# A change to a kernel

A Trainium2 kernel in raw Bass. Each change is traced through the code before it is run; then its result is given, and at the end why.

## The inputs

From the reference program:

~~~python
D_MODEL = 2048
BATCH = 1
SEQ = 256
DEPTH = 2
W_CONV = D_MODEL // 2
HEAD_DIM = 64
N_Q_HEADS = (D_MODEL // 2) // HEAD_DIM
N_KV_HEADS = N_Q_HEADS // 4
GQA_GROUP = N_Q_HEADS // N_KV_HEADS
W_ATT = N_Q_HEADS * HEAD_DIM
W_KV = N_KV_HEADS * HEAD_DIM
W_MIX = W_CONV + W_ATT
IN_SPLITS = [W_CONV, W_CONV, W_CONV, W_ATT, W_KV, W_KV, W_ATT]
W_IN = sum(IN_SPLITS)
CONV_WIDTH = 31
CONV_PAD = CONV_WIDTH // 2
WINDOW = 128
BLK = 128
NUM_BUCKETS = 32
MAX_DISTANCE = 128
PLE_DIM = 256
EPS = 1e-6
NEG = -1e30
DEPTH_2 = 1
D_MIX = D_MODEL
RWKV_HEAD = 64
RWKV_WIDTH = D_MIX // 2
RWKV_HEADS = RWKV_WIDTH // RWKV_HEAD
DECAY_LORA = 64
AAA_LORA = 64
GATE_LORA = 160
GN_EPS = 64e-5
QK_NOPE = 128
QK_ROPE = 64
V_HEAD = 128
MLA_WIDTH = D_MIX - RWKV_WIDTH
MLA_HEADS = MLA_WIDTH // V_HEAD
Q_LORA = 512
KV_LORA = 512
ROPE_THETA = 10000.0
Q_BLOCK = 128
D_FF = 5632
CONV_W = 3
NORM_EPS = 1e-6
NEG_INF = -1e30
D_IN = sum(IN_SPLITS_2)
_drawn_inputs = setup_inputs
def setup_inputs(seed=0):
    out = dict(first_inputs(seed))
    for name, value in second_inputs(seed + 1).items():
        if name != "x":
            out[name + "_2"] = value
    return out
def setup_inputs(seed=0):
    import zlib
    import numpy as np
    out = dict(_drawn_inputs(seed))
    spreads = {}
    factors = {'norm_g': 4.811,
     'conv_b': 3.686,
     'cln_g': 6.134,
     'cln_b': 7.198,
     'sink': 8.0,
     'pe_g': 3.612,
     'rwkv_w2_2': 32.399,
     'rwkv_k_k_2': 15.575,
     'rwkv_gn_w_2': 11.149,
     'rwkv_gn_b_2': 31.183,
     'mla_q_norm_g_2': 8.0,
     'mla_kv_norm_g_2': 5.586,
     'ffn_conv_b_2': 19.193,
     'rwkv_k_a_2': 3.38,
     'ffn_norm_g_2': 5.172}
    for name, (base, spread) in spreads.items():
        noise = np.random.default_rng([zlib.crc32(name.encode()), seed]).standard_normal(out[name].shape)
        drawn = base * np.exp(spread * noise) if base else spread * noise
        out[name] = jnp.asarray(drawn.astype(out[name].dtype))
    for name, factor in factors.items():
        out[name] = (out[name] * factor).astype(out[name].dtype)
    return out
~~~

## The kernel

This version passes the check below. Parts that the changes do not touch are left out, as marked.

~~~python
import numpy as np
from contextlib import ExitStack
import concourse.bass as bass
from concourse import mybir
F32 = mybir.dt.float32
F32R = mybir.dt.float32r
I32 = mybir.dt.int32
ALU = mybir.AluOpType
ACT = mybir.ActivationFunctionType
AX = mybir.AxisListType
P = 128
D = 2048
T = 256
KB = D // P
DEPTH = 2
HEADS, KV_HEADS, DH = 16, 4, 64
TAPS, PAD = 31, 15
BUCKETS, MAX_DIST, WINDOW = 32, 128, 128
# ... lines 19 to 22 left out
EPS = 1e-6
BAND = 384
RING, LEAD = 4, 2
MLA_H, NOPE, ROPE, VH = 8, 128, 64, 128
# ... lines 27 to 29 left out
CH = 32
NCH = T // CH
GN_EPS = 64e-5
# ... lines 33 to 48 left out
    at = 0
# ... lines 50 to 60 left out
class Sig:
    def __init__(self, ctx, nc, name):
        self.sem = ctx.enter_context(nc.semaphore(name))
# ... lines 64 to 68 left out
    def ahead(self, n):
        now = Sig.__new__(Sig)
        now.sem, now.base = self.sem, self.base
        self.base += n
        return now
# ... lines 74 to 88 left out
        self.sig, self.n, self.i, self.per, self.eng = sig, 0, 0, 0, None
# ... lines 90 to 101 left out
        self.i, self.per = i, per
# ... lines 103 to 106 left out
def program(nc, xT, pT, weights, params, sinks, rel_bias, lora, positions, consts, onehot, band_mask, masks, inv_freq, table, chunk_mats, out):
    ctx = ExitStack()
    with ctx:
# ... lines 110 to 133 left out
        sq = place("sq", [P, T])
# ... lines 135 to 140 left out
        small = place("small", [P, 8])
# ... lines 142 to 146 left out
        ps = ctx.enter_context(nc.psum_tensor("ps", [P, 8, 512], F32))
# ... lines 148 to 157 left out
        stat_mm, stat_ms, stat_rt, rs_done = (sig(n) for n in ("stat_mm", "stat_ms", "stat_rt", "rs_done"))
# ... lines 159 to 163 left out
        def spread(x, n, at=1):
# ... lines 165 to 171 left out
        def act_split(act, u0, j, i=0):
            v = u0 + j + LEAD
            act.wait_ge(raw_in[v % RING].sem, 16 * i + 16 * (v // RING + 1))
            act.activation(whi[:, v % RING, :], raw[:, v % RING, :], ACT.Copy).then_inc(hi_done.sem, 1)
# ... lines 176 to 192 left out
        def both_halves(pe, u, b, w0, op, k, start, stop):
            s = u % RING
            cross = ps[:, b, :], whi[:, s, w0:w0 + P], op[:, k, :]
            if not stop:
                pe.matmul(*cross, start=start, stop=False)
            mm = pe.matmul(ps[:, b, 0:T], wlo(s, w0, w0 + P), op[:, k, 0:T], start=False, stop=False)
            if stop:
                mm = pe.matmul(*cross, start=False, stop=True)
            return mm
        def act_cross(act, u0, j, i, b, read, bank=None):
            act.wait_ge(mm_done.sem, 4 * i + (u0 + j + 1))
            act.activation(crossed[:, b, :], ps[:, b if bank is None else bank, T:2 * T], ACT.Copy).then_inc(read.sem, 1)
# ... lines 205 to 224 left out
        def keep_running(pe, u, n, bank):
            s = u % RING
            for _ in range(n):
                pe.matmul(ps[:, bank, :], whi[:, s, 0:P], whi[:, s, 0:512], start=True, stop=True)
# ... lines 229 to 278 left out
        def prologue():
            block = Stage()
            @block.sync
            def _(sp):
# ... lines 283 to 289 left out
                for dst, src in ((ones[:, :], consts[1, :, :]), (ident[:, :], consts[0, :, :]), (head_ones[:, :], consts[2, :, :]),
                                 (sink_b[:, :], sinks.to_broadcast([P, DEPTH * HEADS])),
                                 (rb[:, :], rel_bias), (oh[:, :], onehot), (bm[:, :], band_mask.to_broadcast([HEADS, 512]))):
                    sp.dma_start(dst, src).then_inc(loaded.sem, 16)
                load_unit(sp, 3)
            @block.scalar
            def _(act):
                def high(q):
                    act.wait_ge(*x_in[q](16))
                    for k in range(4 * q, 4 * q + 4):
                        act.activation(opnd[1][:, k, 0:T], hT[:, k, :], ACT.Copy, scale=par_of("norm_g", 0)[:, k:k + 1]).then_inc(hi_new.sem, 1)
                def split(v):
                    act.wait_ge(raw_in[v].sem, 16)
                    act.activation(whi[:, v, :], raw[:, v, :], ACT.Copy).then_inc(hi_done.sem, 1)
                act.wait_ge(ev_done.sem, 2)
                act.activation(small[:, 3:4], small[:, 0:1], ACT.Sqrt)
# ... lines 306 to 309 left out
                split(1)
                high(2)
                high(3)
                split(2)
                for q in range(4):
                    act.activation(quarters(sqs[0], q), quarters(hT, q), ACT.Square).then_inc(sq_in.sem, 1)
# ... lines 316 to 321 stand in the diff
                    v.wait_ge(hi_done.sem, u + 1)
                    v.tensor_tensor(wlo(u), raw[:, u, :], whi[:, u, :].bitcast(F32), ALU.subtract).then_inc(lo_done.sem, 1)
                split(0)
                for k in range(KB):
                    if k == KB // 2:
                        split(1)
# ... lines 328 to 337 left out
                v.tensor_tensor(ssq[:, :], total[:, 0, :], total[:, 1, :], ALU.add).then_inc(x_sum.sem, 1)
                link.end()
                v.wait_ge(*table_mm(1))
                v.tensor_tensor(tb[:, :], ps[0:HEADS, 2, :], bm[:, :], ALU.add).then_inc(table_sb.sem, 1)
            @block.gpsimd
            def _(pool):
# ... lines 344 to 362 stand in the diff
        SLOTS += [("q", 6), ("bz", 6), ("q", 7), ("bz", 7)] + [("az", c) for c in range(CB)]
        GATED = [m for m, (kind, n) in enumerate(SLOTS) if kind in ("glu", "bz", "az")]
        PAIRS = HEADS // 2
        taps_in_part = (8, 8, 8, 7)
        a_in = place("a_in", [P, T + 2 * PAD], at=arena)
# ... lines 368 to 378 left out
        v_tok = place("v_tok", [P, 2, KV_HEADS * DH], at=arena + 9992)
# ... lines 380 to 384 left out
        fr_counts = {"flip_in": 16, "p_in": 16, "p_hi": 1, "p_lo": 1, "gate": 24, "gated": 24, "conv": 1,
# ... lines 386 to 388 left out
                     "mean": 1, "centred": 1, "y_sq": 2, "var_mm": 2, "var": 1, "dev": 1, "inv": 1, "scaled": 1,
# ... lines 390 to 392 left out
        ml, wi, ch, no = {}, {}, {}, {}
# ... lines 394 to 402 left out
        def phase_front(l, u0, op, nxt, ready=None, summed=None):
# ... lines 404 to 407 left out
            stat = stat_here()
# ... lines 409 to 415 left out
            ahead = 1 if l == 0 else 0
# ... lines 417 to 424 left out
            def _(sp):
                def bias(h):
# ... lines 427 to 452 left out
            def _(act):
                def gate(m):
# ... lines 455 to 460 left out
                    act.activation(ps[:, 6, 0:T], src, ACT.Tanh, scale=0.5).then_inc(fr["gate"].sem, 1)
                def put_sink(h):
                    dst = sm[:, :, T:T + 1].rearrange("p (e q) o -> p e (q o)", e=2)
                    act.activation(dst, spread(sink[:, 2 * h:2 * h + 2], 2, 2), ACT.Copy).then_inc(fr["sink"].sem, 1)
                def exps(h):
                    s = st[:, h % 3, :]
                    act.wait_ge(*fr["top"](h + 1))
                    act.activation(s[:, 4:8], s[:, 0:4], ACT.Copy, scale=-1.0).then_inc(fr["neg"].sem, 1)
# ... lines 469 to 475 left out
                def probs(h):
# ... lines 477 to 479 left out
                    act.activation(probsT[:, :, :], ps[:, 2:4, :], ACT.Copy).then_inc(fr["probsT_read"].sem, 1)
                def high(h):
# ... lines 482 to 484 left out
                    act.activation(nxt[:, CB + h, 0:T], ps[:, 7, 0:T], ACT.Copy).then_inc(fr["hi"].sem, 1)
                def affine(f):
# ... lines 487 to 491 left out
                    act.activation(y, y_ln[:, f, :], ACT.Identity, scale=g[:, f:f + 1], bias=b[:, f:f + 1]).then_inc(fr["affine"].sem, 1)
                    act.wait_ge(*fr["affine"](f + 1))
                    act.activation(th[f % 2][:, 0:T], y, ACT.Tanh, scale=0.5).then_inc(fr["th"].sem, 1)
                def conv_high(f):
# ... lines 496 to 498 left out
                    act.activation(nxt[:, f, 0:T], ps[:, fin_bank[f % 2], T:2 * T], ACT.Copy).then_inc(fr["w_hi"].sem, 1)
# ... lines 500 to 502 left out
                for m in range(46):
# ... lines 504 to 511 left out
                    if m == 3:
                        act.wait_ge(*fr["p_in"](16))
                        act.activation(p_hl[:, :, 0:T], p_in[:, :, :], ACT.Copy).then_inc(fr["p_hi"].sem, 1)
                    if m == 7:
                        act.wait_ge(*fr["tok"](1))
                        act.activation(tok_s[:, :, :, :], ps[:, 2:4, :], ACT.Copy).then_inc(fr["tok_read"].sem, 1)
# ... lines 518 to 563 left out
            def _(v):
# ... lines 565 to 571 left out
                def evict(m):
# ... lines 573 to 586 left out
                    else:
                        dst = {"glu": t1[:, 0:T], "v": v_s[:, n % 2, :], "k": k_s[:, n % 2, :], "q": q_s[:, n % 2, :], "bz": bz_s[:, n % 3, :],
# ... lines 589 to 591 left out
                def gated(m):
# ... lines 593 to 595 left out
                    dst, src = {"glu": (a_in[:, PAD:PAD + T], t0[:, 0:T]), "bz": (bz_s[:, n % 3, :], bz_s[:, n % 3, :]), "az": (az[:, n, :], az[:, n, :])}[kind]
# ... lines 597 to 631 left out
                def normed(h):
# ... lines 633 to 639 left out
                    dst = o_norm[:, :, :].rearrange("p q (e d) -> p e q d", e=2)
# ... lines 641 to 650 left out
                def product(f):
                    bank = fin_bank[f % 2]
# ... lines 653 to 693 left out
                        v.tensor_scalar(t2[:, 0:T], ps[:, 5, T:2 * T], 1.0 / (CB * P), EPS, ALU.mult, ALU.add).then_inc(fr["var"].sem, 1)
# ... lines 695 to 731 left out
            def _(pe):
# ... lines 733 to 784 left out
                def mean():
# ... lines 786 to 788 left out
                    mm.then_inc(fr["mean"].sem, 1)
                for m in range(4 * ahead, 44):
# ... lines 791 to 801 left out
                    if m == 7:
# ... lines 803 to 806 left out
                        for j in range(KV_HEADS):
                            for t in range(2):
                                keys = tok_s[:, 1, 1 - t, DH * j:DH * j + DH]
                                for e in range(2):
                                    dst = ps[DH * e:DH * e + DH, 2 + j // 2, (j % 2) * T + t * P:(j % 2) * T + t * P + P]
# ... lines 812 to 869 left out
        def phase_residual(u0, op, nxt, gain=None, gated=False, per_block=1, kb=KB, e_gain=None, e_front=None, squares=0, ready=None, flip=0, wide=False, order=None, early=None):
            n_units = KB * per_block
            if e_gain is not None:
                e_gain = e_gain.rearrange("p (c o) -> p c o", o=1)
                stat = stat_here()
# ... lines 875 to 937 left out
            def _(v):
# ... lines 939 to 941 left out
                def body(j, i, m):
# ... lines 943 to 951 left out
                    if (j + 1) % per_block == 0:
# ... lines 953 to 962 left out
                        elif wide:
# ... lines 964 to 966 left out
                            v.memset(small[:, 1:2], 0.0).then_inc(ev_done.sem, per_block)
                            residual_step(v, link, c, t2[:, 0:T], nxt, gain, new, written, summed)
                        else:
                            v.wait_ge(mm_done.sem, 4 * i + (u + 1))
                            residual_step(v, link, c, ps[:, ((u + flip * per_block) // per_block) % 2, 0:T], nxt, gain, new, written, summed)
                            v.memset(small[:, 1:2], 0.0).then_inc(ev_done.sem, per_block)
# ... lines 973 to 1007 left out
            def _(pe):
                def body(j, i, m, within=None):
                    half = j % per_block
# ... lines 1011 to 1016 left out
                    pe_unit(pe, u0, j, i, op, kb=kb if per_block == 1 else KB, k0=half * KB, start=first, stop=final,
                            bank=((u0 + j) // per_block + flip) % 2, need=1 if flip and opening else per_block, ready=ready if opening else None, wide=wide, order=order if opening else None, within=within)
# ... lines 1019 to 1031 left out
        wa, g0, g1 = uS[:, 24, :], uS[:, 25, :], uS[:, 26, :]
# ... lines 1033 to 1067 left out
        ang = sq
        rs1 = place("rs1", [P, T], at=area + 23 * T)
        decay, cs, k_sq, k_inv, rk = t1, t2, t3, ssq, sq
        mx = {n: sig("mix_" + n) for n in ("lora_in", "mask_in", "prev", "got", "wa", "g", "lora_mm", "lora_t", "sqr", "cs", "exps", "sums", "top", "ln",
# ... lines 1072 to 1080 left out
            rest -= c
        parts.append(float(np.float32(rest)))
        up_blocks = (4, 2, 2, 4, 4, 4, 4)
        def phase_mix(u0, op, ready, summed):
            mu = par_of("mu").rearrange("p (c o) -> p c o", o=1)
            last = u0 + IN2_UNITS - 1
# ... lines 1087 to 1093 stand in the diff
            @stage.sync
            def _(sp):
                sp.dma_start(lora_wa[:, :], lora[:, 0, :]).then_inc(mx["lora_in"].sem, 16)
                sp.dma_start(msk[:, :, :], masks[:, 0:4, :]).then_inc(mx["mask_in"].sem, 16)
                sp.dma_start(eye2[:, :], masks[:, 5, 0:DH]).then_inc(mx["mask_in"].sem, 16)
                for j in range(IN2_UNITS + UP_UNITS):
# ... lines 1100 to 1117 left out
            def _(act):
                def lora_read(n):
# ... lines 1120 to 1125 left out
                    act.activation(a_gate[:, n, :], ps[:, 7, 0:T], ACT.Tanh, scale=0.5, bias=cols[:, 8 + n:9 + n]).then_inc(mx["lora_t"].sem, 1)
                    act.wait_ge(*mx["lora_t"](n + 1))
                    act.activation(k_mix[:, n % 2, :], a_gate[:, n, :], ACT.Identity, scale=cols[:, 16 + n:17 + n], bias=cols[:, 24 + n:25 + n])
                def key_square(n):
                    act.wait_ge(*mx["got"](4 + 3 * n))
                    if n:
                        act.wait_ge(*mx["sums"](n))
                    act.activation(k_sq[:, 0:T], k_[:, n, :], ACT.Square, scale=par_of("k_k")[:, n:n + 1]).then_inc(mx["sqr"].sem, 1)
                def decays(n):
# ... lines 1135 to 1138 left out
                    act.activation(e_neg[:, :], cs[:, 0:T], ACT.Exp, scale=-1.0).then_inc(mx["exps"].sem, 1)
                def key_scale(n):
                    act.wait_ge(*mx["top"](n + 1))
                    act.activation(k_inv[:, :], k_inv[:, :], ACT.Ln).then_inc(mx["ln"].sem, 1)
                    act.wait_ge(*mx["ln"](n + 1))
                    act.activation(k_inv[:, :], k_inv[:, :], ACT.Exp, scale=-0.5).then_inc(mx["inv"].sem, 1)
                def root(x):
                    act.wait_ge(*mx["lat_ms"](x + 1))
                    act.activation(rsm[:, :], rsm[:, :], ACT.Sqrt).then_inc(mx["lat_rt"].sem, 1)
                def highs(x):
                    for c in range(4):
                        act.wait_ge(*mx["lat_n"](4 * x + c + 1))
                        act.activation((c_kv, c_q)[x][:, c, 0:T], latent[:, 4 * x + c, :], ACT.Copy).then_inc(mx["lat_hi"].sem, 1)
                def evict_block(m, b):
                    n = sum(up_blocks[:m]) + b
                    act.wait_ge(*blk_mm(n + 1))
                    bank = 2 + n % 3
                    if m in (1, 2):
                        dst, src = vM[:, b, 512 * (m - 1):512 * m], ps[:, bank, :]
                    else:
                        dst = {0: kT, 3: kT, 4: qT, 5: qT, 6: qT}[m][:, {0: 0, 3: 4, 4: 8, 5: 0, 6: 4}[m] + b, :]
                        src = ps[:, bank, 0:T]
                    act.activation(dst, src, ACT.Copy).then_inc(blk_ev.sem, 1)
# ... lines 1162 to 1168 left out
                def swap_halves(a):
                    o = 32 * (a ^ 1)
                    if a >= 2:
                        act.activation(swapped[32 * a:32 * a + 32, 4, :], uS[o:o + 32, 26, :], ACT.Copy)
                    act.activation(swapped[32 * a:32 * a + 32, 0:4, :], qT[o:o + 32, 8:12, :], ACT.Copy).then_inc(mx["swap"].sem, 1)
                for j in range(IN2_UNITS):
# ... lines 1175 to 1181 stand in the diff
                        act.wait_ge(*mx["got"](1))
                        act.activation(wa[0:64, :], wa[0:64, :], ACT.Tanh).then_inc(mx["wa"].sem, 1)
                    if 3 <= j < SHIFTED:
                        if part == 0:
                            lora_read(n)
# ... lines 1187 to 1190 left out
                    if j == SHIFTED:
                        act.activation(g0, g0, ACT.Tanh, scale=0.5)
                        act.activation(g1[0:32, :], g1[0:32, :], ACT.Tanh, scale=0.5).then_inc(mx["g"].sem, 1)
# ... lines 1194 to 1197 left out
                    if j == 30:
                        act.wait_ge(*mx["inst_in"](16))
                        for x in range(2):
                            ins = act.activation(ps[:, 6 + x, :], inst[:, 512 * x:512 * x + 512], ACT.Copy)
# ... lines 1202 to 1218 left out
                act.activation(cosT[:, :], ang[:, :], ACT.Sin, scale=0.5).then_inc(mx["sincos"].sem, 1)
# ... lines 1220 to 1254 left out
            def _(v):
# ... lines 1256 to 1267 left out
                def both_roots():
                    v.wait_ge(*stat[0](1))
                    link(v.tensor_scalar(sq[:, :], ps[:, 7, 0:T], EPS / D, EPS * EPS, ALU.mult, ALU.add))
                    v.scalar_tensor_tensor(sq[:, :], ps[:, 7, T:2 * T], 1.0 / D, sq[:, :], ALU.mult, ALU.add).then_inc(stat[1].sem, 1)
                    v.tensor_scalar(rs1[:, :], ps[:, 7, 0:T], 1.0 / D, EPS, ALU.mult, ALU.add).then_inc(mx["ms1"].sem, 1)
                    v.wait_ge(*stat[2](1))
                    v.reciprocal(rs[:, :], sq[:, :]).then_inc(stat[3].sem, 1)
                    v.wait_ge(*stat[3](1))
# ... lines 1276 to 1297 left out
                def key_norm(n):
                    v.wait_ge(*mx["sums"](n + 1))
# ... lines 1300 to 1320 left out
                def lower_of(n):
# ... lines 1322 to 1324 left out
                    for c in range(4):
                        rows = slice(CH * c, CH * c + CH)
                        src = ps[rows, 4:6, 0:T].rearrange("p h (s t) -> p h s t", s=2)[:, :, :, CH * c:CH * c + CH]
                        dst = compact[rows, 4 * n:4 * n + 4, :].rearrange("p (s h) t -> p h s t", h=2)
# ... lines 1329 to 1331 left out
                def solve(a, b):
                    for t in range(a, b):
# ... lines 1334 to 1336 left out
                        dst = sol[:, 0:rows, t + 1:CH]
# ... lines 1338 to 1356 left out
                def lows(x):
                    for c in range(4):
                        v.wait_ge(*mx["lat_hi"](4 * x + c + 1))
                        dst = (c_kv, c_q)[x]
# ... lines 1361 to 1453 left out
            def _(pe):
# ... lines 1455 to 1471 left out
                    mm.then_inc(mx["sums"].sem, 1)
# ... lines 1473 to 1510 left out
                for m in range(UP_UNITS):
# ... lines 1512 to 1518 left out
                    for b in range(up_blocks[m]):
                        if n >= 3:
                            pe.wait_ge(*blk_ev(n - 2))
                        bank = 2 + n % 3
# ... lines 1523 to 1544 left out
        sums = ps[:, 2:6, :].rearrange("p b (c t) -> p (b c) t", c=2)
        rw_a, rw_v, rw_p = sig("rwkv_a"), sig("rwkv_v"), sig("rwkv_p")
# ... lines 1547 to 1549 left out
        def phase_mla(u_next, following):
            scale = (NOPE + ROPE) ** -0.5
# ... lines 1552 to 1563 left out
            def _(pe):
                def scores(h):
                    if h >= 3:
                        pe.wait_ge(*ml["biased"](h - 2))
                    for qb in range(2):
                        n = P + P * qb
                        dst = ps[:, 1 + h % 3, P * qb:P * qb + n]
# ... lines 1571 to 1597 left out
            def _(act):
# ... lines 1599 to 1604 left out
                for h in range(MLA_H):
# ... lines 1606 to 1610 left out
                    act.activation(pTm[:, h % 2, :, :], ps[:, 4 + h % 2, 0:3 * P].rearrange("p (x k) -> p x k", x=3), ACT.Copy).then_inc(ml["probsT_read"].sem, 1)
# ... lines 1612 to 1650 left out
        aq = place("aq", [P, 2, 2, P], at=stage0 + 768)
        scm = place("scm", [P, 2, 2, 3, P], at=second + 24 * T)
        def phase_within(u_next):
            items = [(pair, sc) for pair in range(RW_B) for sc in range(2)]
            stage = Stage()
            def transposed(pe, n):
                pair, sc = items[n]
                t = slice(sc * P, sc * P + P)
                if n:
                    pe.wait_ge(*wi["tok_read"](n))
                pe.wait_ge(*wi["ends"](pair + 1))
                for x, src in enumerate((kk[:, pair, t], v_[:, pair, t], chunk_ends[:, pair, sc, 0, :], chunk_ends[:, pair, sc, 1, :])):
                    mm = pe.transpose(ps[:, 2, x * P:x * P + P], src, ident[:, :])
                mm.then_inc(wi["tok"].sem, 1)
            def scores(pe, n):
                pair, sc = items[n]
                t = slice(sc * P, sc * P + P)
                if n:
                    pe.wait_ge(*wi["masked"](n))
# ... lines 1670 to 1673 left out
                mm.then_inc(wi["sc"].sem, 1)
            def masked(v, n):
                v.wait_ge(*wi["sc"](n + 1))
                if n >= 2:
                    v.wait_ge(*wi["ry"](n - 1))
                v.tensor_tensor(scm[:, n % 2, :, :, :], ps[:, 3:5, 0:3 * P].rearrange("p h (x t) -> p h x t", x=3), spread(msk[:, 1:4, :], 2),
                                ALU.mult).then_inc(wi["masked"].sem, 1)
            def first_products(pe):
# ... lines 1682 to 1684 left out
                pe.wait_ge(hi_done.sem, u_next + 1)
# ... lines 1686 to 1689 left out
            def _(pool):
                for pair in range(RW_B):
# ... lines 1692 to 1697 left out
                    ins.then_inc(wi["ends"].sem, 1)
# ... lines 1699 to 1701 left out
            def _(pe):
                pe.wait_ge(*mx["sol_in"](64))
                for n, (pair, sc) in enumerate(items):
# ... lines 1705 to 1707 left out
                    pe.wait_ge(*wi["masked"](n + 1))
                    pe.wait_ge(*wi["tok_read"](n + 1))
                    if n:
                        pe.wait_ge(*wi["ry_read"](n))
                    for h in range(2):
                        mm = pe.matmul(ps[:, 5, DH * h:DH * h + DH], scm[:, y, h, 1, :], tokV[:, y, DH * h:DH * h + DH], start=True, stop=True)
                    mm.then_inc(wi["G"].sem, 1)
# ... lines 1715 to 1718 left out
                    pe.wait_ge(*wi["G_read"](n + 1))
                    for h in range(2):
                        mm = pe.matmul(ps[:, 5, P + P * h:2 * P + P * h], lower[:, 4 * pair + 2 * sc + h, :], tokA[:, y, h, :], start=True, stop=True)
                    mm.then_inc(wi["aq"].sem, 1)
# ... lines 1723 to 1726 left out
                    pe.wait_ge(*wi["aq_read"](n + 1))
# ... lines 1728 to 1734 left out
                    mm.then_inc(wi["ry"].sem, 1)
                    for half in range(2):
                        if n:
                            pe.wait_ge(*wi["mn_read"](2 * n - 1 + half))
# ... lines 1739 to 1741 left out
                        for b, s, h in tiles:
                            pe.matmul(ps[head[h], b, 0:DH], aq[s, y, h, 0:DH], chunk_ends[s, pair, sc, 0, head[h]], start=True, stop=True)
                        for b, s, h in tiles:
                            pe.matmul(ps[head[h], b, DH:P], chunk_ends[s, pair, sc, 0, head[h]], aq[s, y, h, DH:P], start=True, stop=False)
                        for b, s, h in tiles:
                            mm = pe.matmul(ps[head[h], b, DH:P], chunk_ends[s, pair, sc, 1, head[h]], tokV[s, y, head[h]], start=False, stop=True)
                        mm.then_inc(wi["mn"].sem, 1)
                keep_running(pe, u_next, 8, 2)
            @stage.scalar
            def _(act):
                def tokens_read(n):
                    pair, sc = items[n]
                    y = n % 2
                    act.wait_ge(*wi["tok"](n + 1))
                    if n >= 2:
                        act.wait_ge(*wi["mn"](2 * (n - 1)))
                    act.activation(tokA[:, y, :, 0:DH], ps[:, 2, 0:P].rearrange("p (h d) -> p h d", h=2), ACT.Copy)
                    act.activation(tokV[:, y, :], ps[:, 2, P:2 * P], ACT.Copy)
                    act.activation(chunk_ends[:, pair, sc, :, :], ps[:, 2, 2 * P:4 * P].rearrange("p (x d) -> p x d", x=2), ACT.Copy).then_inc(wi["tok_read"].sem, 1)
                def step_out(n):
                    pair, sc = items[n]
                    act.wait_ge(*wi["mn_read"](2 * n + 2))
                    act.activation(step_n[:, pair, sc, :, :], held[:, :, :], ACT.Copy).then_inc(wi["held"].sem, 1)
                tokens_read(0)
                for n, (pair, sc) in enumerate(items):
                    y = n % 2
                    act.wait_ge(*wi["G"](n + 1))
# ... lines 1769 to 1778 stand in the diff
                for n, (pair, sc) in enumerate(items):
                    t = slice(sc * P, sc * P + P)
                    if n + 1 < len(items):
                        masked(v, n + 1)
                    v.wait_ge(*wi["ry"](n + 1))
                    v.tensor_tensor(r_[:, pair, t], ps[:, 5, 0:P], r_[:, pair, t], ALU.add)
                    v.tensor_copy(kk[:, pair, t], ps[:, 5, 3 * P:4 * P]).then_inc(wi["ry_read"].sem, 1)
                    if n:
                        v.wait_ge(*wi["held"](n))
                    for half in range(2):
                        v.wait_ge(*wi["mn"](2 * n + half + 1))
                        for c in (2 * half, 2 * half + 1):
                            v.scalar_tensor_tensor(step_m[:, pair, sc, c, :], eye2[:, :], pc[:, pair, 4 * sc + c:4 * sc + c + 1], ps[:, 6 * half + c % 2, 0:DH],
                                                   ALU.mult, ALU.add)
                            ins = v.tensor_copy(held[:, c, :], ps[:, 6 * half + c % 2, DH:P])
                        ins.then_inc(wi["mn_read"].sem, 1)
            return stage
        held = place("held", [P, 4, DH], at=word_rows)
        step_m = place("step_m", [P, RW_B, 2, 4, DH], at=area + 24 * T)
        step_n = place("step_n", [P, RW_B, 2, 4, DH], at=second + 8 * T)
        state = place("state", [P, 2, RW_B, DH], at=stage0)
        lora_g = place("lora_g", [P, 2, 1024], at=arena + 8 * T)
        gate_w = place("gate_w", [P, RW_B, T], at=area)
        early_bank = (6, 7, 0, 1)
        def early_products(pe, u0, n, ks, op):
            u = u0 + n
            pe.wait_ge(lo_done.sem, u + 1)
            for k in ks:
                both_halves(pe, u, early_bank[n], k * P, op, k, k == ks[0] and k != 8 or n >= 2 and k == 8, False)
        def phase_chain(u_next, op):
            gn_w, gn_b = par_of("gn_w"), par_of("gn_b")
            stage = Stage()
            @stage.sync
            def _(sp):
                sp.wait_ge(*wi["sc"](2 * RW_B))
                sp.dma_start(lora_g[:, :, :], lora[:, 1:3, :]).then_inc(no["lora"].sem, 16)
            @stage.gpsimd
            def _(pool):
                pool.wait_ge(*ch["state"](1))
                pool.wait_ge(*ch["mla_hi"](1))
                pool.tensor_tensor(op[:, 12:16, T:2 * T], y_mla[:, 4:8, :], op[:, 12:16, 0:T].bitcast(F32), ALU.subtract).then_inc(ch["mla_lo"].sem, 1)
                pool_split(pool, u_next, 0)
                pool_split(pool, u_next, 1)
                pool.wait_ge(*ch["mla_hi"](2))
# ... lines 1823 to 1828 stand in the diff
                act_split(act, u_next, 1)
                for x in range(RW_B // 2):
                    if x == RW_B // 2 - 1:
                        act.wait_ge(*ch["state"](NCH - 1))
                        act.activation(op[:, 8:12, 0:T], y_mla[:, 0:4, :], ACT.Copy).then_inc(ch["mla_hi"].sem, 1)
                    act.wait_ge(*ch["g"](x + 1))
                    for n in (2 * x, 2 * x + 1):
                        ins = act.activation(gate_w[:, n, :], ps[:, x % 2, (n % 2) * T:(n % 2) * T + T], ACT.Copy, scale=gn_w[:, n:n + 1])
                    ins.then_inc(ch["g_read"].sem, 1)
            @stage.tensor
            def _(pe):
                def gates(x):
                    if x == 0:
                        pe.wait_ge(*no["lora"](16))
# ... lines 1843 to 1852 stand in the diff
                    if c > 1:
                        pe.wait_ge(*ch["y_read"](c - 1))
                    for todo in ("next", "y"):
                        if todo == "next" and c == NCH - 1:
                            continue
                        for pair in range(RW_B):
                            for h in range(2):
                                r = slice(DH * h, DH * h + DH)
                                s = state[r, c % 2, pair, :]
                                if todo == "next":
                                    mm = pe.matmul(ps[r, 2 + h, pair * DH:pair * DH + DH], step_m[r, pair, c // 4, c % 4, :], s, start=True, stop=True)
                                else:
                                    mm = pe.matmul(ps[r, 4 + h, pair * CH:pair * CH + CH], s, r_[r, pair, c * CH:c * CH + CH], start=True, stop=True)
                        mm.then_inc(ch[todo].sem, 1)
                    if c == 1:
                        pe.wait_ge(*ch["mla_lo"](1))
                    if c <= 2:
                        early_products(pe, u_next, c - 1, range(12, 16), op)
# ... lines 1871 to 1873 left out
            def _(v):
                v.wait_ge(*wi["held"](2 * RW_B))
                v.tensor_copy(state[:, 1, :, :], step_n[:, :, 0, 0, :]).then_inc(ch["state"].sem, 1)
                for c in range(1, NCH):
                    if c < NCH - 1:
                        v.wait_ge(*ch["next"](c))
# ... lines 1880 to 1883 left out
                        ins.then_inc(ch["state"].sem, 1)
                    v.wait_ge(*ch["y"](c))
                    for h in range(2):
                        r = slice(DH * h, DH * h + DH)
                        dst = kk[r, :, c * CH:c * CH + CH]
                        ins = v.tensor_tensor(dst, ps[r, 4 + h, 0:T].rearrange("p (b t) -> p b t", b=RW_B), dst, ALU.add)
                    ins.then_inc(ch["y_read"].sem, 1)
                    if c >= 4:
                        x = c - 4
                        v.wait_ge(*ch["g_read"](x + 1))
                        for n in (2 * x, 2 * x + 1):
                            ins = v.scalar_tensor_tensor(bonus[:, n, :], bonus[:, n, :], gn_b[:, n:n + 1], ps[:, x % 2, (n % 2) * T:(n % 2) * T + T], ALU.add, ALU.mult)
                        ins.then_inc(ch["shift"].sem, 1)
            return stage
        def phase_norm(u_next, op):
            y, sq_, rstd = kk, uS[:, 0:8, :], uS[:, 16:24, :]
            stage = Stage()
            stage.written = lambda n: no["lo"]((n + 1) // 2)
            def half(x, h):
                return x[:, 4 * h:4 * h + 4, :]
            def pair_of(x, n):
                return x[:, 2 * n:2 * n + 2, :]
            @stage.tensor
            def _(pe):
                keep_running(pe, u_next, 4, 2)
# ... lines 1909 to 1934 stand in the diff
                for n in range(4):
                    act.wait_ge(*no["gated"](n + 1))
                    act.activation(pair_of(op, n)[:, :, 0:T], pair_of(gate_w, n), ACT.Copy).then_inc(no["hi"].sem, 1)
            @stage.vector
            def _(v):
                link = dve_chain.start(v)
# ... lines 1941 to 1949 stand in the diff
                    link(v.tensor_tensor(half(gate_w, h), half(y, h), half(gate_w, h), ALU.mult))
                def low_part(n):
                    v.wait_ge(*no["hi"](n + 1))
                    v.tensor_tensor(pair_of(op, n)[:, :, T:2 * T], pair_of(gate_w, n), pair_of(op, n)[:, :, 0:T].bitcast(F32), ALU.subtract).then_inc(no["lo"].sem, 1)
                for n in range(4):
                    v.wait_ge(*no["rstd"](n // 2 + 1))
                    link(v.tensor_tensor(pair_of(gate_w, n), pair_of(gate_w, n), pair_of(rstd, n), ALU.mult))
                    v.tensor_tensor(pair_of(gate_w, n), pair_of(gate_w, n), pair_of(bonus, n), ALU.add).then_inc(no["gated"].sem, 1)
# ... lines 1958 to 1964 left out
        def phase_ffn_up(u0, blocks, c0, op, ready=None, summed=None):
# ... lines 1966 to 1968 left out
            stat = stat_here() if ready is not None else None
            conv_done, tanh, written, read = ff_t.ahead(blocks), ff_a.ahead(blocks), hl_done.ahead(blocks), cross_read.ahead(n_units)
# ... lines 1971 to 1976 left out
            def _(act):
                def body(j, i, m):
# ... lines 1979 to 1982 left out
                    if j % 2:
                        act.wait_ge(conv_done.sem, conv_done.base + 2 * i + j // 2 + 1)
                        act.activation(t2[:, 0:T], t1[:, 0:T], ACT.Tanh, scale=0.5).then_inc(tanh.sem, 1)
                units(act, u0, n_units, body, head=4)
            @stage.vector
            def _(v):
                link = dve_chain.start(v)
                link(v.memset(t0[:, 0:2], 0.0))
                def body(j, i, m):
# ... lines 1992 to 1997 left out
                    v.tensor_tensor(sq[:, :], ps[:, u % 2, 0:T], crossed[:, u % 2, :], ALU.add).then_inc(ev_done.sem, 1)
# ... lines 1999 to 2024 left out
        def phase_out(summed, squared):
            parts = ((0, 1), (1, 2), (2, 4), (4, 8), (8, 12), (12, 16))
            stat, new = stat_here(), h_new.ahead(len(parts))
            stage = Stage()
            @stage.tensor
            def _(pe):
# ... lines 2031 to 2033 left out
                pe.matmul(ps[:, 7, 0:T], ones[:, :], sq[:, :], start=False, stop=True).then_inc(stat[0].sem, 1)
# ... lines 2035 to 2084 left out
def _buckets():
    rel = np.arange(512) - 255
    half = BUCKETS // 2
# ... lines 2088 to 2099 left out
def _lay_out(x):
    units = np.zeros((NU, P, UNIT), np.float32)
    at = 0
# ... lines 2103 to 2119 left out
    g1 = np.concatenate([hg[:, P:], np.zeros((D, 32), np.float32), kpe], axis=1)
# ... lines 2121 to 2154 left out
                      ("ff_b", "ffn_conv_b_2"), ("final_g2", "final_norm_g_2")):
        col(name, 0, vec(x[key]))
    col("ff_w", 0, x["ffn_conv_w_2"][0].reshape(3, FF_KB, P).transpose(2, 1, 0))
    mu = x["rwkv_mu_2"][0]
    mu = np.concatenate([mu[:3072], mu[3072:3072 + 256], mu[3328:3360], np.zeros(96, np.float32)])
# ... lines 2160 to 2166 stand in the diff
    consts[3] = np.eye(P)[::-1]
    consts[2, :DH, :DH] = consts[2, DH:, DH:] = 1.0
    onehot, band = _buckets()
    half = ROPE // 2
    inv = (np.float32(10000.0) ** (-np.arange(half, dtype=np.float32) / np.float32(half))).astype(np.float32)
    return {
# ... lines 2173 to 2175 left out
        "rel_bias": np.ascontiguousarray(x["rel_bias"]), "lora": lora,
        "positions": np.ascontiguousarray(x["positions_2"].reshape(1, T)), "consts": consts, "onehot": onehot, "band_mask": band,
        "masks": _masks(),
        "inv_freq": np.stack([np.tile(inv, 4), np.tile(np.repeat(np.float32([-1, 1]), half), 2)], 1),
# ... lines 2180 to 2183 left out
def _masks():
    s, t = np.arange(P)[:, None], np.arange(P)[None, :]
    same = s // CH == t // CH
# ... lines 2187 to 2192 left out
    m[:DH, 5, :DH] = m[DH:, 5, :DH] = np.eye(DH)
# ... lines 2194 to 2207 left out
~~~

## The check

Each version is built for the chip and then run in the instruction-level simulator with its race detector on. The run must end, and the outputs must be finite and agree with the reference within bounds. A version can fail by a data race, a semaphore race, a deadlock, NaN or inf, wrong values, a read of memory that it has not written, or a refusal by the build. The simulator fills memory that was never written with NaN and refuses most reads of bytes that still belong to an earlier tile. The race detector takes semaphore waits and drains, with what follows from them, as order. Queue order serves between TensorE's matmuls and transposes, except in the row-tile case below; on another engine it does not order a compute instruction's write after an earlier compute instruction's read, whatever the distance. It also counts as data races, when nothing orders them, two engines on one PSUM bank and 32-partition quadrant, reads included; two matmuls from different row tiles of one tiling mode into one bank and quadrant; and two Pool instructions in which different Q7 cores both read or both write the same 16 partitions, the cores being counted from each operand's start partition. A wait on an engine's compute instruction covers its earlier compute instructions. Most reads of SBUF or PSUM bytes last written under another tensor's name are refused, padding included.

## Change 1, to the kernel above

~~~diff
--- before.py
+++ after.py
@@ -316,6 +316,8 @@
                 split(3)
             @block.vector
             def _(v):
+                v.memset(small[:, 6:7], GN_EPS)
+                v.memset(small[:, 7:8], EPS)
                 v.memset(small[:, 0:1], 0.0).then_inc(ev_done.sem, 2)
                 g = par_of("norm_g", 0)
                 def split(u):
@@ -344,19 +346,17 @@
                 pool.memset(small[:, 2:3], 0.0).then_inc(sq_done.sem, 1)
             sq_done.passed(1)
             return block
-        def stat_here():
-            return [x.ahead(1) for x in (stat_mm, stat_ms, stat_rt, rs_done)]
+        def stat_here(mean=0):
+            return [x.ahead(n) for x, n in ((stat_mm, 1), (stat_ms, mean), (stat_rt, 1), (rs_done, 1))]
         def stat_pe(pe, stat, bank=7):
             pe.matmul(ps[:, bank, 0:T], ones[:, :], ssq[:, :], start=True, stop=True).then_inc(stat[0].sem, 1)
-        def stat_dve(v, stat, bank=7):
-            v.wait_ge(*stat[0](1))
-            v.tensor_scalar(sq[:, :], ps[:, bank, 0:T], 1.0 / D, EPS, ALU.mult, ALU.add).then_inc(stat[1].sem, 1)
+        def stat_dve(v, stat):
             v.wait_ge(*stat[2](1))
             v.reciprocal(rs[:, :], sq[:, :]).then_inc(stat[3].sem, 1)
             v.wait_ge(*stat[3](1))
-        def stat_act(act, stat):
-            act.wait_ge(*stat[1](1))
-            act.activation(sq[:, :], sq[:, :], ACT.Sqrt).then_inc(stat[2].sem, 1)
+        def stat_act(act, stat, bank=7):
+            act.wait_ge(*stat[0](1))
+            act.activation(sq[:, :], ps[:, bank, 0:T], ACT.Sqrt, scale=1.0 / D, bias=small[:, 7:8]).then_inc(stat[2].sem, 1)
         SLOTS = [("val", 0), ("glu", 0), ("v", 0), ("v", 1), ("k", 0), ("k", 1), ("val", 1), ("glu", 1)]
         for g in range(6):
             SLOTS += [("q", g), ("bz", g), ("val", g + 2), ("glu", g + 2)]
@@ -1087,7 +1087,7 @@
             lat_bank = ((last - 1) % 2, T)
             gains = [par_of("kv_g"), par_of("q_g")]
             inst_ps = ps[:, 6:8, :].rearrange("p b (s t) -> p (b s) t", t=CH)
-            stat = stat_here()
+            stat = stat_here(1)
             def bank_of(j):
                 return 4 if j == 2 else (u0 + j) % 2
             stage = Stage()
@@ -1175,7 +1175,8 @@
                     act_split(act, u0, j)
                     n, part = (j - 3) // 3, (j - 3) % 3
                     if j == 0:
-                        stat_act(act, stat)
+                        act.wait_ge(*stat[1](1))
+                        act.activation(sq[:, :], sq[:, :], ACT.Sqrt).then_inc(stat[2].sem, 1)
                         act.wait_ge(*mx["ms1"](1))
                         act.activation(rs1[:, :], rs1[:, :], ACT.Sqrt).then_inc(mx["rt1"].sem, 1)
                     if j == 1:
@@ -1769,10 +1770,10 @@
                     act.activation(tokA[:, y, :, DH:P], ps[:, 5, 0:P].rearrange("p (h d) -> p h d", h=2), ACT.Copy).then_inc(wi["G_read"].sem, 1)
                     if n:
                         step_out(n - 1)
+                    act.wait_ge(*wi["aq"](n + 1))
+                    act.activation(aq[:, y, :, :], ps[:, 5, P:3 * P].rearrange("p (h d) -> p h d", h=2), ACT.Copy).then_inc(wi["aq_read"].sem, 1)
                     if n + 1 < len(items):
                         tokens_read(n + 1)
-                    act.wait_ge(*wi["aq"](n + 1))
-                    act.activation(aq[:, y, :, :], ps[:, 5, P:3 * P].rearrange("p (h d) -> p h d", h=2), ACT.Copy).then_inc(wi["aq_read"].sem, 1)
                 step_out(len(items) - 1)
             @stage.vector
             def _(v):
@@ -1823,6 +1824,7 @@
                 pool.tensor_tensor(op[:, 8:12, T:2 * T], y_mla[:, 0:4, :], op[:, 8:12, 0:T].bitcast(F32), ALU.subtract).then_inc(ch["mla_lo"].sem, 1)
             @stage.scalar
             def _(act):
+                act.activation(g1[32:64, :], g1[0:32, :], ACT.Copy)
                 act.wait_ge(*wi["mn"](4 * RW_B))
                 act.activation(op[:, 12:16, 0:T], y_mla[:, 4:8, :], ACT.Copy).then_inc(ch["mla_hi"].sem, 1)
                 act_split(act, u_next, 0)
@@ -1843,10 +1845,12 @@
                     if x >= 2:
                         pe.wait_ge(*ch["g_read"](x - 1))
                         pe.wait_ge(*ch["shift"](x - 1))
-                    for n in (2 * x, 2 * x + 1):
-                        dst = ps[:, x % 2, (n % 2) * T:(n % 2) * T + T]
-                        pe.matmul(dst, lora_g[:, 0, n * P:n * P + P], g0, start=True, stop=False)
-                        mm = pe.matmul(dst, lora_g[0:32, 1, n * P:n * P + P], g1[0:32, :], start=False, stop=True)
+                    for y in range(2):
+                        n = 2 * x + y
+                        pe.matmul(ps[:, x % 2, y * T:y * T + T], lora_g[:, 0, n * P:n * P + P], g0, start=y == 0, stop=False)
+                    for y in range(2):
+                        n = 2 * x + y
+                        mm = pe.matmul(ps[:, x % 2, y * T:y * T + T], lora_g[32 * y:32 * y + 32, 1, n * P:n * P + P], g1[32 * y:32 * y + 32, :], start=False, stop=True)
                     mm.then_inc(ch["g"].sem, 1)
                 for c in range(1, NCH):
                     pe.wait_ge(*ch["state"](c))
@@ -1909,26 +1913,27 @@
                 pe.wait_ge(*ch["y_read"](NCH - 1))
                 for h in range(2):
                     head_sums(pe, y, h)
-                pe.wait_ge(*ch["mla_lo"](2))
-                early_products(pe, u_next, 0, range(8, 12), op)
+                keep_running(pe, u_next, 2, 6)
                 for h in range(2):
                     pe.wait_ge(*no["sq"](h + 1))
                     head_sums(pe, sq_, h)
+                pe.wait_ge(*ch["mla_lo"](2))
+                early_products(pe, u_next, 0, range(8, 12), op)
                 early_products(pe, u_next, 1, range(8, 12), op)
                 for n in (2, 3):
                     pe.wait_ge(*ch["g_read"](n + 1))
                     pe.wait_ge(*ch["shift"](n + 1))
                     early_products(pe, u_next, n, range(8, 16), op)
-                pe.wait_ge(*no["var"](2))
-                keep_running(pe, u_next, 5, 2)
+                pe.wait_ge(*no["ln"](2))
+                keep_running(pe, u_next, 2, 2)
             @stage.scalar
             def _(act):
                 for h in range(2):
                     act.wait_ge(*no["centred"](h + 1))
                     act.activation(half(sq_, h), half(y, h), ACT.Square).then_inc(no["sq"].sem, 1)
                 for h in range(2):
-                    act.wait_ge(*no["var"](h + 1))
-                    act.activation(half(rstd, h), half(rstd, h), ACT.Ln).then_inc(no["ln"].sem, 1)
+                    act.wait_ge(*rw_p(h + 3))
+                    act.activation(half(rstd, h), half(sums, h), ACT.Ln, scale=1.0 / DH, bias=small[:, 6:7]).then_inc(no["ln"].sem, 1)
                 for h in range(2):
                     act.wait_ge(*no["ln"](h + 1))
                     act.activation(half(rstd, h), half(rstd, h), ACT.Exp, scale=-0.5).then_inc(no["rstd"].sem, 1)
@@ -1941,9 +1946,6 @@
                 for h in range(2):
                     v.wait_ge(*rw_p(h + 1))
                     v.scalar_tensor_tensor(half(y, h), half(sums, h), -1.0 / DH, half(y, h), ALU.mult, ALU.add).then_inc(no["centred"].sem, 1)
-                for h in range(2):
-                    v.wait_ge(*rw_p(h + 3))
-                    v.tensor_scalar(half(rstd, h), half(sums, h), 1.0 / DH, GN_EPS, ALU.mult, ALU.add).then_inc(no["var"].sem, 1)
                 v.wait_ge(*ch["g_read"](RW_B // 2))
                 v.wait_ge(*no["centred"](2))
                 for h in range(2):
@@ -2160,7 +2162,7 @@
     col("mu", 0, vec(mu))
     lora = np.zeros((P, 3, 1024), np.float32)
     lora[0:64, 0], lora[64:128, 0] = x["rwkv_w2_2"][0], x["rwkv_a2_2"][0]
-    lora[:, 1], lora[0:32, 2] = x["rwkv_g2_2"][0][:P], x["rwkv_g2_2"][0][P:]
+    lora[:, 1], lora[0:32, 2], lora[32:64, 2] = x["rwkv_g2_2"][0][:P], x["rwkv_g2_2"][0][P:], x["rwkv_g2_2"][0][P:]
     consts = np.zeros((4, P, P), np.float32)
     consts[0] = np.eye(P)
     consts[1] = 1.0
~~~

### Trace

1. Hunks in order.
 - Prologue vector: memsets `small[:, 6:7]` and `small[:, 7:8]` with GN_EPS and EPS.
 - `stat_here`/`stat_dve`/`stat_act`: the Vector scale-and-eps goes; Scalar reads `ps[:, bank, 0:T]` (bank 7) with Sqrt and a bias from `small`; `stat_ms` advances by `mean`.
 - `phase_mix`: `stat_here(1)`, and the old Sqrt body inline.
 - `phase_within` scalar: the aq copy moves ahead of `tokens_read(n + 1)`.
 - `phase_chain` scalar: copy of `g1[0:32]` into `g1[32:64]`.
 - `gates`: K=128 products first, then two K=32 products at rows 0 and 32, banks 0 and 1.
 - `phase_norm` tensor: `keep_running(pe, u_next, 2, 6)`, a moved `early_products`, and a last wait on `ln`.
 - `phase_norm` scalar and vector: Ln straight from `sums`; `var` is gone.
 - Host `lora[32:64, 2]` duplicates rows 0:32.

2. Are `small` columns 6 and 7 written before use? The memsets precede `v.memset(small[:, 0:1], 0.0).then_inc(ev_done.sem, 2)` on the same engine, and Scalar does `act.wait_ge(ev_done.sem, 2)` in the prologue. A wait on an instruction covers the earlier ones, so both columns are ready. The tile is `[P, 8]`, so column 7 is inside it. The printed lines use only columns 0 to 3 otherwise.

3. Does the new `stat_act` read and write legally? Scalar may read PSUM, and a [P,1] bias is legal. It waits `stat[0](1)`, raised in `stat_pe` by the ones matmul on `ssq`. It now writes `sq` without a Vector instruction between. The matmul itself depends on the `ssq` result; in `phase_ffn_up` Vector writes `sq` under `ev_done`, and those writes belong to units preceding or following `stat[3]`. Exact neighbours of the call are left out, so this stays unverified but shows no fault.

4. Do the `stat_ms` counts agree? With `mean=0` no one increments or waits on `stat[1]` in the ordinary phases. In `phase_mix`, `both_roots` increments `stat[1]` once on the `scalar_tensor_tensor`, the base advances by 1, and the inline `act.wait_ge(*stat[1](1))` matches. The count holds.

5. Can the aq move deadlock? For item n, Tensor waits `G_read(n+1)`, then issues `aq`. Scalar raises `G_read(n+1)` before waiting `aq(n+1)`. For n=0, G_read(1), aq(1), then tokens_read(1) waiting tok(2). `transposed(1)` waits `tok_read(1)`, raised by `tokens_read(0)`. `step_out(n-1)` still precedes both. Overwriting `aq[:, y]` at n=2 needs the mn products of item 0; `tokens_read(2)`, run in trip 1, waited mn(2), which is item 0's both halves. At the last item n=15, tokens_read(15) waited mn(28), item 13. The buffer is free, and no cycle appears in the printed waits.

6. Is the copy into `g1[32:64]` visible to Tensor? It carries no increment, but the next counted Scalar instruction raises `mla_hi(1)`; Pool waits on it before raising `mla_lo(1)`, and Tensor waits `mla_lo(1)` at c == 1. The calls of `gates` are in lines 1871 to 1873, after that wait in the loop body, as printed order shows. For the source, `g1[0:32]` was last written in `phase_mix`, and Scalar's `mn_read` waits since then, on later Vector instructions, cover it. Start partition 32 with 32 rows is legal.

7. Are the K=32 operands the right bytes? `lora_g` loads `lora[:, 1:3, :]`, so `lora_g[32:64, 1]` is `lora[32:64, 2]`, now the same weights as rows 0:32. The values match. Both operands start at partition 32 for y=1, so the row tile is legal.

8. Accumulation bits in `gates`, x=0: y=0 K=128 `start=True` clears bank 0's bits and writes columns 0:256. y=1 K=128 `start=False` finds columns 256:512 clear and overwrites. The K=32 products then add. The Trainium skill's PSUM page allows exactly this pattern for disjoint columns, so the sums are right in program order.

9. Is program order enough between the two K=32 products? The y=0 one is `lora_g[0:32, 1, ...]`, `g1[0:32, :]`: row tile 0. The y=1 one is `lora_g[32:64, 1, ...]`, `g1[32:64, :]`: row tile 32. Same tiling mode, 32 rows by 128 columns. Destinations are `ps[:, 0, 0:256]` and `ps[:, 0, 256:512]`: all four quadrants of bank 0 for both. They are adjacent in the queue with no wait between. The Trainium skill's PSUM page says different row tiles may not access one bank at the same time, that software must synchronise them, and that such a pair raises the collision error; disjoint columns do not help. The check counts it as a data race and gives queue order no force across row tiles. The old code used row tile 0 only (`lora_g[0:32, 1, ...]`) beside a full-K product, so no two row tiles of one mode met. The pair occurs for every x: x=0 bank 0, x=1 bank 1, x=2 bank 0, x=3 bank 1. This is a certain conflict.

10. `keep_running(pe, u_next, 2, 6)` in `phase_norm`: what is in bank 6? `early_bank = (6, 7, 0, 1)`, and at c == 1 `early_products(pe, u_next, 0, range(12, 16), op)` left unit 0's partial sum for k=12..15 in bank 6. The filler does `pe.matmul(ps[:, 6, :], whi[...], ..., start=True, stop=True)` over all 512 columns, overwriting it. The following `early_products(..., 0, range(8, 12), op)` has start `k == ks[0] and k != 8 or n >= 2 and k == 8`, false for n=0, k=8, so it adds onto the filler. A second fault: finite wrong values, later in the program than step 9.

11. Norm Ln: Scalar waits `rw_p(h + 3)`, raised after the squares' head sums, and reads `sums` (banks 2 to 5), half h being banks 2-3 or 4-5. The final filler writes bank 2 after `no["ln"](2)`, which covers both halves. Vector's reads of `sums` end at `centred`, waited before the squares. The destination `rstd` is `uS[:, 16:24]`, clear of g0 and g1 at 24 to 26. Bias 6e-4 class GN_EPS with scale 1/DH equals the old formula.

12. Two faults stand. The row-tile conflict in `gates` belongs to `phase_chain`, is independent of timing, and is met by the race detector before the spoiled bank 6 can reach an output. The wrong sum of step 10 would surface only if the race were not reported. The forecast is a data race on PSUM banks 0 and 1 between the two K=32 matmuls.

Verdict before the run: it fails with a data race (chance of passing: 2 in 100).

### Result

The version failed with a data race.

~~~text
PsumBankConflict: PSUM bank conflict (core 0): PE WRITE(ps) and the earlier PE WRITE(ps) both use PSUM bank 0, partitions 0-31, and nothing orders them: the earlier instruction is PE instruction #8462 and engine PE is only synchronized with PE instructions through #8419. PSUM collision: two Tensor Engine matmuls from different row tiles (stationary operands at SBUF partitions 0 and 32, tiling mode 32x128) write the same PSUM bank quadrant (partitions 0-127 and 0-127) without ordering. The PE array runs different row tiles of one tiling mode concurrently; on trn2 this is NRT error 1004 (PSUM_COLLISION) at 4 or more fp32 columns per matmul and silently wrong sums at 1-2 columns.
Prior Instruction I-18204 :  PE Matmult out=[dt.float32@ps_set:[[4096, 128], [1, 256]]] in=[dt.float32@uS_103_set+6656:[[8960, 32], [1, 256]], dt.float32@lora_g_147_set+1024:[[2048, 32], [1, 128]]] start_tensor_calc=False stop_tensor_calc=True tile_size=(32, 128) tile_position=(0, 0) 
Current Instruction I-18205 :  PE Matmult out=[dt.float32@ps_set+256:[[4096, 128], [1, 256]]] in=[dt.float32@uS_103_set+293376:[[8960, 32], [1, 256]], dt.float32@lora_g_147_set+66688:[[2048, 32], [1, 128]]] start_tensor_calc=False stop_tensor_calc=True tile_size=(32, 128) tile_position=(32, 0)  update:S[fr_y_sq]++1
~~~

## Trying a fix

Step 9 names it: I-18204 and I-18205 are the `y=0` and `y=1` K=32 products, row tiles 0 and 32 in bank 0. A repair needs one row tile per bank; choosing it by `x % 2` gives that. Step 10's filler in bank 6 is cured too.

~~~diff
--- before.py
+++ after.py
@@ -1851,5 +1851,6 @@
                     for y in range(2):
                         n = 2 * x + y
-                        mm = pe.matmul(ps[:, x % 2, y * T:y * T + T], lora_g[32 * y:32 * y + 32, 1, n * P:n * P + P], g1[32 * y:32 * y + 32, :], start=False, stop=True)
+                        rows = slice(32 * (x % 2), 32 * (x % 2) + 32)
+                        mm = pe.matmul(ps[:, x % 2, y * T:y * T + T], lora_g[rows, 1, n * P:n * P + P], g1[rows, :], start=False, stop=True)
                     mm.then_inc(ch["g"].sem, 1)
                 for c in range(1, NCH):
@@ -1914,5 +1915,6 @@
                 for h in range(2):
                     head_sums(pe, y, h)
-                keep_running(pe, u_next, 2, 6)
+                pe.wait_ge(*no["centred"](1))
+                keep_running(pe, u_next, 2, 2)
                 for h in range(2):
                     pe.wait_ge(*no["sq"](h + 1))
~~~

Bank 0 now takes K=32 products only from row tile 0, bank 1 only from row tile 32, with equal weights and gates. The filler writes bank 2 after `centred(1)`, so Vector has read it and bank 6 keeps its partial sum. The new wait has an earlier, independent producer. The main risk is left-out code: a count still kept for `var`, or a reader of `stat[1]`, which the first failure may have hidden. Chance of passing: 80 in 100.

The patched version stopped with an error in the simulator.

~~~text
RuntimeError: I-18205: start=False matmul into ps outside an open accumulation group in that PSUM bank (none started, already stopped, or the data belongs to another group): missing start=True?
~~~

### A second try, on top of the first

The run shows that the bank conflict is gone and that a second fault behind it now shows: I-18205, the `y=1` K=32 product, was the current instruction of the first message too. For `x=0` the four products into bank 0 run in this order: K=128 with `y=0` and `start=True`, K=128 with `y=1` and `start=False`, K=32 with `y=0` and `stop=True`, then K=32 with `y=1` and `start=False`. The third ends the bank's group, so the fourth meets the message's "already stopped". The change set this off: one start now opens a group for both column halves, but each half still stops it. With one start for both halves and the products in this order, the repair supplies one stop, on the bank's last product, so `stop=y == 1`. A second `start=True` would clear the bits of the other half's open sum.

~~~diff
--- before.py
+++ after.py
@@ -1852,5 +1852,5 @@
                         n = 2 * x + y
                         rows = slice(32 * (x % 2), 32 * (x % 2) + 32)
-                        mm = pe.matmul(ps[:, x % 2, y * T:y * T + T], lora_g[rows, 1, n * P:n * P + P], g1[rows, :], start=False, stop=True)
+                        mm = pe.matmul(ps[:, x % 2, y * T:y * T + T], lora_g[rows, 1, n * P:n * P + P], g1[rows, :], start=False, stop=y == 1)
                     mm.then_inc(ch["g"].sem, 1)
                 for c in range(1, NCH):
~~~

Each bank's four products now form one group, opened by the first and stopped by the last, whose increment of `ch["g"]` is what Scalar waits for before reading. No count and no operand changes. Left for the run to show are the parts after `gates`: the filler in bank 2 behind `centred(1)`, the direct Ln from `sums`, and left-out users of `var` or `stat[1]`. Chance of passing: 83 in 100.

The patched version passed the check.

The run confirms, in the simulator only as the patched version was not run on a chip, that the whole patch passes. It cures the fault: the two K=32 products of one `x` share a row tile, which gives up their overlap. The first try's "A repair needs one row tile per bank" is too strict: a semaphore wait that orders the two products would also do. No run tested the bank 2 filler and its wait alone.

## Why change 1 failed

The deciding rule is in the Trainium skill's PSUM page: matmuls from different row tiles may not write one bank and quadrant at the same time, and software must order them. Before the change, each K=32 product of `gates` was in row tile 0, so queue order was enough.

The second fault has its own rule, the simulator's: a matmul with `start=False`, called as these are, needs a group still open in its bank, so a group that spans both column halves may be stopped only by its last product. Before the change each half had its own start and stop, and the first half was complete when the second one's start cleared the bits. This is a refusal by the simulator. By the same page `last_mm` has no observable effect on hardware, so the early stop alone would leave a chip's sums as they are.

A chip would be harmed by the first fault: the page reports error 1004 at four or more fp32 columns per matmul, and these have 256. The bank 6 filler of step 10, which the patch also removes, would give a chip wrong sums.

The trace in hindsight. The forecast of a data race was right, and step 9 decided it.

Step 8 is right about the bits: the second half finds them clear and overwrites. It overlooked the stop flags, so step 12's "Two faults stand" is one short. The stop on the `y=0` K=32 product showed only once the race was gone.

Step 11 is false in a detail: "clear of g0 and g1 at 24 to 26". `wa` is 24, `g0` 25 and `g1` 26; `uS[:, 16:24, :]` is still clear.

Step 10's fault follows from the code but was not run to an output: the 512-column filler overwrites the bank 6 partial sum of unit 0. The patched version has the filler in bank 2 instead. Steps 10 and 12 miss that the simulator's check of accumulation groups would likely refuse this before any wrong value reached an output.

Steps 3, 4 and 6 rest partly on left-out lines: the callers of `stat_act`, the other phases and the calls of `gates`. The pass supports, in the simulator only, the memset biases, the semaphore counts, the moved aq copy and the `g1` copy, all of which the patched version keeps.

To carry over. When a change moves one of two small-K matmuls, with only the queue between them, to another 32-row start partition, compare their output banks and quadrants. If they are in one tiling mode and share a quadrant of one bank, disjoint columns and queue order do not protect them; a wait between them or separate banks would. When it also merges two accumulation groups of a bank under one start, leave one stop, on the last product.
